# A change to a kernel

A Trainium2 kernel in raw Bass. Each change is traced through the code before it is run; then its result is given, and at the end why.

## The inputs

From the reference program:

~~~python
D_MODEL = 1024
BATCH = 1
SEQ = 512
DEPTH = 2
DEC_BATCH = 8
DEC_SEQ = 1
PAST_LEN = 2048
PAGE_SIZE = 128
N_MIXERS = 2
N_GMLP = (DEPTH + 1) // 2
N_ATT = DEPTH // 2
CHUNK = 128
GMLP_WIDTH = 2 * D_MODEL
GMLP_GROUPS = 8
GMLP_GROUP_DIM = GMLP_WIDTH // GMLP_GROUPS
N_HEADS = 16
HEAD_DIM = D_MODEL // N_HEADS
N_KV_HEADS = 4
GROUP = N_HEADS // N_KV_HEADS
IDX_HEADS = 8
IDX_DIM = 64
TOPK_MAX = 256
Q_BLOCK = 128
ROPE_THETA = 10000.0
IDX_SCALE = (IDX_DIM ** -0.5) * (IDX_HEADS ** -0.5)
ATT_SIZES = (N_HEADS * HEAD_DIM, N_KV_HEADS * HEAD_DIM, N_KV_HEADS * HEAD_DIM,
             IDX_HEADS * IDX_DIM, IDX_DIM, IDX_HEADS)
ATT_PROJ = sum(ATT_SIZES)
PEER_HEADS = 8
N_KEYS = 128
N_EXPERTS = N_KEYS * N_KEYS
PEER_TOPK = 16
PEER_KEY_DIM = 256
PEER_HALF = PEER_KEY_DIM // 2
PEER_BLOCK = 128
EPS = 1e-6
kernel_name = "gmlp_dsa_peer_hybrid_step"
~~~

The reference program's inputs, by name, type and shape:

~~~text
x_prompt: float32 [1, 512, 1024]
x_sample: float32 [8, 1, 1024]
cache_k: float32 [1, 160, 128, 4, 64]
cache_v: float32 [1, 160, 128, 4, 64]
cache_idx_k: float32 [1, 160, 128, 64]
page_table: int32 [8, 16]
norm_mix_g: float32 [2, 1024]
norm_ffn_g: float32 [2, 1024]
gmlp_w_in: float32 [1, 1024, 4096]
gmlp_v_g: float32 [1, 2048]
gmlp_w_s: float32 [1, 8, 128, 128]
gmlp_b_s: float32 [1, 8, 128]
gmlp_w_out: float32 [1, 2048, 1024]
att_w_in: float32 [1, 1024, 2120]
att_q_norm_g: float32 [1, 64]
att_k_norm_g: float32 [1, 64]
att_idx_k_norm_g: float32 [1, 64]
att_w_out: float32 [1, 1024, 1024]
peer_w_q: float32 [2, 1024, 2048]
peer_sub_k1: float32 [2, 128, 128]
peer_sub_k2: float32 [2, 128, 128]
peer_u: float32 [2, 16384, 1024]
peer_v: float32 [2, 16384, 1024]
~~~

## The kernel

This version passes the check below. Parts that the changes do not touch are left out, as marked.

~~~python
import math
from contextlib import ExitStack
import numpy as np
import concourse.bass as bass
from concourse import mybir
F32 = mybir.dt.float32
F32R = mybir.dt.float32r
BF16 = mybir.dt.bfloat16
U32 = mybir.dt.uint32
I32 = mybir.dt.int32
ALU = mybir.AluOpType
ACT = mybir.ActivationFunctionType
AX = mybir.AxisListType.X
P = 128
D = 1024
KC = D // P
TP, TS = 512, 8
T = TP + TS
HT = T // 2
NB = 5
BLOCK = [(b * P, P) for b in range(4)] + [(TP, TS)]
# ... lines 22 to 25 left out
NHEAD, NKV, HD, IH = 16, 4, 64, 8
# ... lines 27 to 31 left out
D0 = TP - ND
NSG = D0 // TG
NGR = NSG + 1
NDOT = NGR * TOPK
EDGE = 4
PAIRS = EDGE * TOPK + (TOPK - EDGE) * EDGE
NG = ND // TG
NDB = TP // P
SR = PH * TS
RB = 4
GRP = 8
LOW = -3.0e38
PHASES = [("v_in", VT), ("u_in", VT), ("w_out", VT), ("q0", HTN), ("s0", NK), ("y0", NK),
          ("att", 20), ("ao", 8), ("q1", HTN), ("s1", NK), ("y1", NK)]
BASE = {}
N_SLABS = 0
for _name, _n in PHASES:
    BASE[_name] = N_SLABS
    N_SLABS += _n
LEN = dict(PHASES)
DVE_TILES = {}
_t = 0
for _name, _n in PHASES:
    DVE_TILES[_name] = _t
    _t += {"w_out": 8, "s0": 0, "s1": 0}.get(_name, _n)
MIX_AFTER = [[]] * 6 + [[0], [1], [2, 3], [4, 5], [6, 7], [8, 9], [10, 11], [12, 13], [14], [15]]
ACT_TILES = {"s0": 0, "s1": NK}
class Count:
    def __init__(self):
        self.at = 0
    def up(self, by=1):
        self.at = self.at + by
        return by
OUTS = {"yT": (P, KC, T), "chunk_v": (TS, WIDTH), "kT": (HD, NKV, T), "vT": (P, 2, T), "kiT": (HD, T)}
TILES = [("ki", 0)] + [("qi", j) for j in range(4)] + [("k", j) for j in range(NKV // 2)] + [
# ... lines 67 to 72 stand in the diff
SK = PAST + 1
UNIT = 4
NU = PAGES // UNIT
UK = UNIT * P
IDX_SCALE = (HD ** -0.5) * (IH ** -0.5)
KEEP_P, KEEP_S = 128, 256
LANES = P // TS
ITEMS = 4 * NHEAD
DIGITS = 32 // 4 + 3
STEPS = NU * TS
OUT = -1.0e30
SP_SAMPLES = 5
DIGIT_AFTER = [min(3 * k + 5, STEPS - 1) for k in range(DIGITS)]
ROUNDS_FIRST = KEEP_P // 8 - DIGITS
VSLOTS, VPAGES = 3, 2
VSTEPS = PAGES // VPAGES
VSTAGES = 2 * VSTEPS
def build(nc, a, outs, layers=2):
    LAST_L = layers - 1
    stop_slab = N_SLABS if layers == 2 else BASE["att"]
    es = ExitStack()
    with es:
        def sem(name):
            return es.enter_context(nc.semaphore(name))
        START = 16512
        def at(name, shape, dt, offset):
            assert offset + int(np.prod(shape[1:])) * mybir.dt.size(dt) <= 212800, (name, offset)
            return nc.alloc_sbuf_tensor_at(name, shape, dt, offset=START + offset)
        place = [0]
        def sb(name, shape, dt=F32):
            t = at(name, shape, dt, place[0])
            place[0] += (int(np.prod(shape[1:])) * mybir.dt.size(dt) + 31) // 32 * 32
            return t
        x = sb("x", [P, KC, T])
        h_at = place[0]
        h_hi = sb("h_hi", [P, KC, T], F32R)
# ... lines 109 to 114 left out
        ident = sb("ident", [P, P])
# ... lines 116 to 217 left out
        y_hi = [take("y_hi0", [P, GRP, ND], F32R), h_hi]
# ... lines 219 to 259 left out
        oS_tok = at("oS_tok", [P, 4 * P], F32, qi_at + 3 * 2048)
        pT_s = again_take("pT_s", [P, PAGES, P])
# ... lines 262 to 268 left out
        e8 = take("e8", [P, TS])
# ... lines 270 to 282 left out
        pnew = take("pnew", [P, TS])
        pnewT = take("pnewT", [TS, P])
        oS = take("oS", [P, 8, TS])
        smx = take("smx", [P, 4])
        unit = [at(f"unit{r}", [P, UNIT, 2 * P], F32, raw_at + place_of * 4 * D) for r, place_of in enumerate((2, 3, 6, 7))]
        ik = at("ik", [P, NU, TS, UNIT, HD], F32, take.end)
        logits = take("logits", [P, SK])
        vquad = [take(f"vquad{r}", [P, 4, VPAGES, 2 * P]) for r in range(VSLOTS)]
        tableB = take("tableB", [P, TS * PAGES], I32)
        rstdA = take("rstdA", [P, T])
        rstd2 = take("rstd2", [P, T])
        pageP = at("pageP", [P, TS * PAGES], U32, ms_at)
        rowno = take("rowno", [P, 1])
        h_take = region(h_at)
        relu_s = h_take("relu_s", [HD, SK])
        score = h_take("score", [P, SK])
        behind = h_take("behind", [P, SK])
        wiB = h_take("wiB", [HD, TS, LANES])
        passed = h_take("passed", [P, SK], BF16)
        tied = at("tied", [P, SK], F32, h_at)
        assert h_take.end <= h_at + 2 * 4 * KC * T
        acc = es.enter_context(nc.psum_tensor("acc", [P, 2, 2, 512], F32))
        misc = es.enter_context(nc.psum_tensor("misc", [P, 4, 512], F32))
# ... lines 306 to 325 left out
        dve_step, act_step = sem("dve_step"), sem("act_step")
# ... lines 327 to 349 left out
        ik_loaded = [sem(f"ik_loaded{u}") for u in range(NU)]
        ik_loaded_act = [sem(f"ik_loaded_act{u}") for u in range(NU)]
        prep_done, prep_taken = sem("prep_done"), sem("prep_taken")
# ... lines 353 to 366 left out
        s_max_done, s_exp_done, s_prob_done = sem("s_max_done"), sem("s_exp_done"), sem("s_prob_done")
        s_ptr_done, s_pT_done = sem("s_ptr_done"), sem("s_pT_done")
        s_pv_done, oS_done = sem("s_pv_done"), sem("oS_done")
# ... lines 370 to 373 left out
        oS_tok_done, oS_turned = sem("oS_tok_done"), sem("oS_turned")
# ... lines 375 to 396 left out
        def _(sp):
# ... lines 398 to 404 left out
            sp.dma_start(ident[:], a["ident"]).then_inc(loaded, 16)
# ... lines 406 to 461 left out
            def page(b, u, j):
                at_page = b * PAGES + u * UNIT + j
                return sp.value_load(tableB[0:1, at_page:at_page + 1], min_val=0, max_val=NPOOL - 1)
            loads(4, BASE["s0"] + 4)
            def load_unit(k):
                u, b = divmod(k, TS)
                pages = [page(b, u, j) for j in range(UNIT)]
                sp.wait_ge(unit_used, k + 1)
                for j in range(UNIT):
                    sp.dma_start(unit[k % 4][:, j, :], a["ck"][bass.ds(pages[j], 1)].squeeze(0)).then_inc(
                        unit_loaded[k % 4], 16)
            def load_index_keys(u):
                for b in range(SP_SAMPLES):
                    for j in range(UNIT):
# ... lines 476 to 486 left out
            if layers == 2:
                sp.wait_ge(att_loaded, 16 * N_ATT)
                for u in range(NU - 1):
# ... lines 490 to 495 left out
                load_index_keys(NU - 1)
# ... lines 497 to 508 left out
                for s in range(VSLOTS, VSTAGES):
# ... lines 510 to 513 left out
        def _(pe):
# ... lines 515 to 549 left out
            hh = lambda c: h_hi[:, c, :]
# ... lines 551 to 554 left out
            def turn_v_tile(n, par):
                for b, (t0, w) in enumerate(BLOCK):
                    last = pe.transpose(misc[0:w, 2 * par + b // 4, (b % 4) * P:(b % 4 + 1) * P],
                                        vT[:, par, t0:t0 + w], ident[:])
# ... lines 559 to 618 left out
            def peer(l):
                base = BASE[f"s{l}"]
                done = [0]
                h_dense = lambda c: h_hi[:, c, D0:TP]
                l_dense = lambda c: h_lo[:, c, D0:TP]
# ... lines 624 to 656 left out
                def group_h(g):
# ... lines 658 to 661 left out
                    for c in range(KC):
                        last = pe.transpose(acc[0:n, 1, c // 4, (c % 4) * P:(c % 4 + 1) * P], hS[:, c, 0:n], ident[:])
# ... lines 664 to 670 left out
                for b, (t0, w) in enumerate(BLOCK[:NDB]):
# ... lines 672 to 688 left out
                    for k in range(3):
                        last = pe.transpose(misc[:, 2, k * P:(k + 1) * P],
                                            route[:, k].rearrange("p h k -> p (h k)"), ident[:])
# ... lines 692 to 722 left out
            def attention():
# ... lines 724 to 760 left out
                for b in range(4):
                    pe.transpose(misc[:, 2, b * IH:(b + 1) * IH], wiT[0:IH, b * P:(b + 1) * P], ident[0:IH, 0:IH])
                pe.matmul(misc[0:HD, 3, 0:TS], sel8[:], wiT[0:IH, TP:T], start=True, stop=True).then_inc(prep_done, 1)
# ... lines 764 to 771 left out
                for k in range(STEPS):
# ... lines 773 to 776 left out
                    if b == 0:
                        if u >= 2:
                            pe.wait_ge(s_relu_done, 2 * (u - 1))
                        pe.wait_ge(ik_loaded[u], 16 * UNIT * SP_SAMPLES)
                        pe.wait_ge(ik_loaded_act[u], 16 * UNIT * (TS - SP_SAMPLES))
                    for half in range(2):
                        rows = slice(half * HD, (half + 1) * HD)
                        last = pe.matmul((acc[0:HD, 1, u % 2, 0:UK // 2] if half == 0 else misc[0:HD, u % 2, 0:UK // 2]
                                          ).rearrange("p (j x) -> p j x", j=UNIT),
# ... lines 786 to 788 left out
                pe.wait_ge(s_relu_done, 2 * (NU - 1))
                for b in range(TS):
                    last = pe.matmul(acc[0:HD, 1, 0, 0:1], qiM[0:HD, b * HD:(b + 1) * HD], kiT[0:HD, TP + b:TP + b + 1],
                                     start=b == 0, stop=b == TS - 1)
                last.then_inc(ik_used, 1)
                pe.wait_ge(prep_taken, 1)
                for u in range(NU + 1):
                    n = UK if u < NU else 1
                    pe.wait_ge(s_relu_done, 2 * NU + 1)
                    if u >= 2:
                        pe.wait_ge(s_score_taken, u - 1)
                    pe.matmul(misc[:, u % 2, 0:n], wiB[:].rearrange("p b j -> p (b j)"),
                              relu_s[:, u * UK:u * UK + n], start=True, stop=True).then_inc(s_score_done, 1)
                pe.wait_ge(qM_ready, 1)
                pe.wait_ge(s_score_taken, NU + 1)
                for k in range(STEPS):
                    u, b = divmod(k, TS)
                    if b == 0 and u >= 2:
                        pe.wait_ge(s_log_taken, u - 1)
                    pe.wait_ge(unit_loaded[k % 4], 16 * UNIT * (k // 4 + 1))
                    for p in range(2):
                        last = pe.matmul(misc[:, 2 + u % 2, :].rearrange("p (j x) -> p j x", j=UNIT),
                                         qM[:, p, b * P:(b + 1) * P], unit[k % 4][:, :, p * P:(p + 1) * P],
                                         start=b == 0 and p == 0, stop=b == TS - 1 and p == 1)
                    last.then_inc(unit_used, 1)
                    for d in range(DIGITS):
                        if DIGIT_AFTER[d] == k:
                            pe.wait_ge(hit_ready, d + 1)
                            pe.matmul(misc[:, 0, 0:1], lane_sum[:], hit[:], start=True, stop=True).then_inc(digit_done, 1)
                pe.wait_ge(s_log_taken, NU - 1)
                for b in range(TS):
                    for p in range(2):
                        last = pe.matmul(misc[:, 2, 0:1], qM[:, p, b * P:(b + 1) * P], knew[:, p, b:b + 1],
                                         start=b == 0 and p == 0, stop=b == TS - 1 and p == 1)
                last.then_inc(s_new_done, 1)
                pe.wait_ge(s_log_taken, NU + 1)
                pe.wait_ge(relu_done, 3 * IH)
                for j in range(2):
                    for b, (t0, w) in enumerate(BLOCK):
# ... lines 828 to 844 stand in the diff
                    out = [misc[b * 32:b * 32 + 32, 2, half * 2 * P:(half + 1) * 2 * P] for b in range(4)]
                    rows = [slice((4 * half + b) // 2 * 32, (4 * half + b) // 2 * 32 + 32) for b in range(4)]
                    if j == 0:
                        pe.wait_ge(vquad_loaded[slot], 16 * 4 * (s // VSLOTS + 1))
                    else:
                        pe.wait_ge(vquad_gathered[slot], 16 * 4 * (s // VSLOTS + 1))
                    for b in range(4):
                        last = pe.matmul(out[b], pT_s[:, step * VPAGES + j, rows[b]], vquad[slot][:, b, j, :],
                                         start=step == 0 and j == 0, stop=False)
                    if j == VPAGES - 1:
                        last.then_inc(vquad_used, 1)
                    if step == VSTEPS - 1 and j == VPAGES - 1:
                        for b in range(4):
                            last = pe.matmul(out[b], pnewT[:, rows[b]], v_tok[0:TS, 4, :], start=False, stop=True)
                        if half:
                            last.then_inc(s_pv_done, 1)
                def log_of(i):
                    b, h = divmod(i, NHEAD)
                    p0 = (h % 2) * HD
                    pe.matmul(log_bank[i % 3][:, 0:(b + 1) * P], qA[p0:p0 + HD, h // 2, b * P:(b + 1) * P],
                              kT2[p0:p0 + HD, h // 4, 0:(b + 1) * P], start=True, stop=True).then_inc(log_done, 1)
                def turn(i):
                    b, h = divmod(i, NHEAD)
                    pe.wait_ge(exp_done, i + 1)
                    if i >= 2:
                        pe.wait_ge(pT_done, i - 1)
                    if b and h in (1, 2):
                        pe.wait_ge(oT_lo, 2 * b)
                    for k in range(b + 1):
                        last = pe.transpose(acc[:, 1, i % 2, k * P:(k + 1) * P], prob[i % 5][:, k * P:(k + 1) * P],
                                            ident[:])
                    last.then_inc(ptr_done, 1)
                def pv(i):
                    b, h = divmod(i, NHEAD)
                    pe.wait_ge(pT_done, i + 1)
                    if i >= 2:
                        pe.wait_ge(o_done, i - 1)
                    for k in range(b + 1):
                        last = pe.matmul(misc[:, i % 2, 0:HD], probT[i % 2][:, k, :],
                                         v_tok[:, k, (h // 4) * HD:(h // 4 + 1) * HD], start=k == 0, stop=k == b)
                    last.then_inc(pv_done, 1)
                def block_output(b):
                    pe.wait_ge(o_done, NHEAD * (b + 1))
                    pe.wait_ge(pT_done, min(NHEAD * (b + 1) + 1, ITEMS))
                    for k in range(8):
                        last = pe.transpose(acc[:, 1, k // 4, (k % 4) * P:(k % 4 + 1) * P], o_tok[:, k * P:(k + 1) * P],
# ... lines 891 to 898 stand in the diff
                        if i >= 2:
                            pe.wait_ge(log_taken, i - 1)
                        log_of(i)
                        log_of(i + 1)
                    if 3 <= i < ITEMS + 3:
# ... lines 904 to 915 stand in the diff
            pe.wait_ge(h_lo_done, KC)
            peer(0)
            if layers == 2:
                attention()
                linear("ao")
                linear("q1", 3)
                pe.wait_ge(h_lo_done, 2 * KC)
                peer(1)
        @block.scalar
        def _(act):
            step = Count()
            for par in range(2):
                act.sem_inc(act_stored[par], 16)
                act.sem_inc(gate_stored[par], 16)
            def split(q, r, first=False):
                act.wait_ge(raw_loaded[r], q * 16 + 16)
                if not first:
                    act.wait_ge(slab_done, q * 4 + (r - 3))
                act.activation(w_hi[r][:], raw[r][:], ACT.Copy).then_inc(hi_done, 1)
            def ahead(q, r, last=False, first=False):
                if not last:
                    split(q + 1 if r >= 2 else q, (r + 2) % 4, first)
            def square(k, c):
                act.activation(sq[:, c, :], x[:, c, :], ACT.Square).then_inc(sq_done, 1)
            def gained(k, c):
                act.activation((h_hi if k in (0, 2) else xg_hi)[:, c, :], x[:, c, :], ACT.Copy,
                               scale=gains[:, k, c:c + 1]).then_inc(xg_hi_done, 1)
            def root(k):
                act.wait_ge(sumsq_done, k + 1)
                act.activation(rms[:].rearrange("p (h t) -> p h t", h=2), misc[:, 0:2, 0:HT], ACT.Sqrt, bias=eps,
                               scale=1.0 / D).then_inc(rms_done, 1)
            def normed(k, c):
                act.wait_ge(hf_done, k // 2 * KC + c + 1)
                act.activation(h_hi[:, c, :], sq[:, c, :], ACT.Copy).then_inc(h_hi_done, 1)
            def queries(l, k):
# ... lines 951 to 968 left out
            def v_steps(q, first):
                for r in range(4):
# ... lines 971 to 973 left out
                    if not (first and r == 0):
# ... lines 975 to 977 left out
                        act.activation(vtok_tile(m, 0, 4), misc[:, 2 * par, :].rearrange("p (b f) -> p b f", b=4),
                                       ACT.Copy)
                        act.activation(vtok_tile(m, 4, 5), misc[0:TS, 2 * par + 1, 0:P].unsqueeze(1),
                                       ACT.Copy).then_inc(vtok_done, 1)
# ... lines 982 to 989 left out
            act.activation(vtok_tile(VT - 1, 0, 4), misc[:, 2, :].rearrange("p (b f) -> p b f", b=4), ACT.Copy)
            act.activation(vtok_tile(VT - 1, 4, 5), misc[0:TS, 3, 0:P].unsqueeze(1), ACT.Copy).then_inc(vtok_done, 1)
# ... lines 992 to 1006 left out
            for f in range(VT):
# ... lines 1008 to 1012 left out
                act.activation(g_hi[:, f, :], u[:, f, :], ACT.Copy).then_inc(g_hi_done, 1)
# ... lines 1014 to 1030 left out
            def peer(l):
# ... lines 1032 to 1047 left out
                def take_gates(half, cpar, hpar, w=HG):
                    for q in range(2):
                        act.wait_ge(gate_mm, half * 2 + q + 1)
                        t0 = hpar * HG + q * 4
                        act.activation(gout[cpar][:, :, t0:t0 + 4].rearrange("p i t -> p t i"),
                                       misc[:, q, :].rearrange("p (t i) -> p t i", t=4),
                                       ACT.Copy).then_inc(gate_taken, 1)
# ... lines 1055 to 1070 left out
                def hi_part(j, c, par):
                    act.wait_ge(y_mult, j * GRP + (W0 + c + 1))
                    act.activation(y_hi[par][:, c, 0:ND], abuf[par][:, c, :], ACT.Copy).then_inc(y_hi_done, 1)
                act.wait_ge(s_sc_done, l + 1)
                act.activation(scS[0:SR], acc[0:SR, 0, 1, 0:2 * P].rearrange("p (s i) -> p s i", s=2),
                               ACT.Copy).then_inc(s_sc_taken, 1)
                for b, (t0, w) in enumerate(BLOCK[:NDB]):
                    B = l * NDB + b
                    for j in range(4):
                        act.wait_ge(score_done, 4 * B + j + 1)
                        act.activation(sc[:, 4 * j:4 * j + 4, :].rearrange("p k i -> p (k i)"),
                                       misc[:, j, :], ACT.Copy).then_inc(score_taken, 1)
# ... lines 1083 to 1099 left out
                    act.activation(idxT[:, :, lo - D0:t0 + P - D0],
                                   misc[:, 2, 0:2 * P].rearrange("p (k t) -> p k t", k=2)[:, :, lo - t0:P],
                                   ACT.Copy).then_inc(act_step, step.up())
                    act.wait_ge(act_step, step.at)
                    act.activation(gateT[:, lo - D0:t0 + P - D0], misc[:, 2, 2 * P + lo - t0:3 * P], ACT.Copy).then_inc(
# ... lines 1105 to 1119 left out
                def group_out(g):
# ... lines 1121 to 1125 left out
                    act.activation(v_out[0:n].rearrange("p (k d) -> p k d", k=2), v_sum, ACT.Copy).then_inc(v_out_done, 1)
# ... lines 1127 to 1155 left out
            def attention():
# ... lines 1157 to 1166 left out
                def page(b, u, j):
                    return act.value_load(tableB[0:1, b * PAGES + u * UNIT + j:b * PAGES + u * UNIT + j + 1], min_val=0,
                                          max_val=NPOOL - 1)
                def load_unit(k):
                    u, b = divmod(k, TS)
                    pages = [page(b, u, j) for j in range(UNIT)]
                    act.wait_ge(unit_used, k + 1)
                    for j in range(UNIT):
                        act.dma_start(unit[k % 4][:, j, :], a["ck"][bass.ds(pages[j], 1)].squeeze(0)).then_inc(
                            unit_loaded[k % 4], 16)
                def load_index_keys(s):
                    u, b = s // 4, SP_SAMPLES + s % 4
                    if b < TS:
                        for j in range(UNIT):
# ... lines 1181 to 1183 left out
                for s in range(NT):
# ... lines 1185 to 1189 left out
                    if 1 <= s < 1 + 4 * NU:
# ... lines 1191 to 1203 left out
                def take_index(u):
                    if u < NU:
                        n = UK
                        keys = relu_s[:, u * UK:u * UK + n].rearrange("p (j h x) -> p j h x", j=UNIT, h=2)
                        act.activation(keys[:, :, 0], acc[0:HD, 1, u % 2, 0:UK // 2].rearrange(
                            "p (j x) -> p j x", j=UNIT), ACT.Relu).then_inc(s_relu_done, 1)
                        act.activation(keys[:, :, 1], misc[0:HD, u % 2, 0:UK // 2].rearrange(
                            "p (j x) -> p j x", j=UNIT), ACT.Relu).then_inc(s_relu_done, 1)
                    else:
                        act.activation(relu_s[:, PAST:SK], acc[0:HD, 1, 0, 0:1], ACT.Relu).then_inc(s_relu_done, 1)
                def take_logits(u, n):
                    act.activation(logits[:, u * UK:u * UK + n], misc[:, 2 + (u % 2), 0:n], ACT.Copy).then_inc(
                        s_log_taken, 1)
                act.wait_ge(slab_done, base + NT)
                act.dma_start(behind[:], a["behind"].partition_broadcast(P)).then_inc(behind_loaded, 16)
                for k in range(STEPS):
                    if k < 3 * IH:
                        n = (2 + k // IH) * P
                        act.wait_ge(idx_done, k + 1)
                        if k >= 2:
                            act.wait_ge(idx_added, k - 1)
                        act.activation(relu[k % 2][:, 0:n], acc[:, 0, k % 2, 0:n], ACT.Relu).then_inc(relu_done, 1)
                    if k % TS == TS - 1:
                        act.wait_ge(ik_used, k + 1)
                        take_index(k // TS)
                act.wait_ge(ik_used, STEPS + 1)
                take_index(NU)
                for u in range(NU + 1):
                    n = UK if u < NU else 1
                    act.wait_ge(s_score_done, u + 1)
                    act.activation(score[:, u * UK:u * UK + n], misc[:, u % 2, 0:n], ACT.Copy).then_inc(s_score_taken, 1)
                act.sem_inc(hi_done, ATT_SLABS - NT)
                for r in range(2):
                    split(BASE["ao"] // 4, r)
                for k in range(STEPS):
                    if k % TS == TS - 1:
                        act.wait_ge(unit_used, 4 + k + 1)
                        take_logits(k // TS, UK)
                    if k % 2 == 0 and 2 <= k and k + 3 < STEPS:
                        load_unit(k + 3)
                act.wait_ge(s_new_done, 1)
                take_logits(NU, 1)
                act.wait_ge(prep_done, 2)
                act.activation(v_tok[:, 0:4, :].rearrange("p b (j f) -> p j b f", j=2),
                               misc[:, 2:4, :].rearrange("p j (b f) -> p j b f", b=4), ACT.Copy).then_inc(act_step,
                                                                                                          step.up())
                act.activation(v_tok[0:TS, 4, :], acc[0:TS, 0, 0, 0:2 * P], ACT.Copy).then_inc(prep_taken, 1)
# ... lines 1251 to 1263 stand in the diff
                    act.wait_ge(log_taken, i + 1)
                    act.activation(prob[i % 5][:, 0:n], prob[i % 5][:, 0:n], ACT.Exp, bias=nmx[:, i:i + 1],
                                   scale=-1.0, accum_out=psums[:, i:i + 1]).then_inc(exp_done, 1)
                def take_turned(i):
                    b = i // NHEAD
                    act.wait_ge(ptr_done, i + 1)
                    if i >= 2:
                        act.wait_ge(pv_done, i - 1)
# ... lines 1272 to 1279 stand in the diff
                                           acc[:, 1, k, :].rearrange("p (k t) -> p k t", t=P), ACT.Copy).then_inc(
                                oT_hi, 1)
                    if 3 <= i < ITEMS + 3:
# ... lines 1283 to 1305 stand in the diff
                        act.wait_ge(acc_free_dve, DVE_TILES["ao"] + s - 2 + 3)
                        gained(3, s - 2)
                        square(3, s - 2)
                for c in range(6, KC):
                    act.wait_ge(acc_free_dve, DVE_TILES["ao"] + c + 3)
                    gained(3, c)
                    square(3, c)
            peer(0)
            if layers == 2:
                act.wait_ge(acc_free_dve, DVE_TILES["att"] - 2 + 3)
                square(2, 6)
                act.wait_ge(acc_free_dve, DVE_TILES["att"] + 2)
                for c in range(KC):
                    gained(2, c)
                square(2, KC - 1)
                attention()
                queries(1, 3)
                peer(1)
        @block.vector
        def _(dve):
            step = Count()
            dve.sem_inc(acc_free_dve, 2)
            dve.sem_inc(acc_free_act, 2)
            dve.sem_inc(gate_taken, 2)
            dve.sem_inc(unit_used, 4)
            def root(k, out):
                dve.wait_ge(rms_done, k + 1)
                dve.reciprocal(out, rms[:]).then_inc(rstd_done, 1)
                dve.wait_ge(rstd_done, k + 1)
            def gained(k, c):
                dve.wait_ge(xg_hi_done, k * KC + c + 1)
                hi, lo = (h_hi, h_lo) if k in (0, 2) else (xg_hi, xg_lo)
                dve.scalar_tensor_tensor(lo[:, c, :], x[:, c, :], gains[:, k, c:c + 1], hi[:, c, :].bitcast(F32),
                                         ALU.mult, ALU.subtract).then_inc(xg_lo_done, 1)
            def normed(k, c):
                dve.scalar_tensor_tensor(sq[:, c, :], x[:, c, :], gains[:, k, c:c + 1], rstd[:], ALU.mult,
                                         ALU.mult).then_inc(hf_done, 1)
            def normed_low(k, c):
                dve.wait_ge(h_hi_done, k // 2 * KC + c + 1)
                dve.tensor_tensor(h_lo[:, c, :], sq[:, c, :], h_hi[:, c, :].bitcast(F32),
# ... lines 1346 to 1390 left out
            dve.reciprocal(vrstd[:, 0:4], vrms[:, 0:4]).then_inc(vrstd_done, 1)
            dve.reciprocal(vrstd[0:TS, 4:5], vrms[0:TS, 4:5]).then_inc(vrstd_done, 1)
# ... lines 1393 to 1398 left out
            def mixed(f):
# ... lines 1400 to 1403 left out
                dve.tensor_tensor(mixb[:, par, 0:TP].rearrange("p (b t) -> p b t", b=4),
                                  misc[:, 2 * par, :].rearrange("p (b t) -> p b t", b=4),
                                  mbias[:, g, :].unsqueeze(1).to_broadcast([P, 4, P]), ALU.add).then_inc(mix_added, 1)
                dve.tensor_scalar(mixb[:, par, TP:T], misc[:, 2 * par + 1, 0:TS], mbias[:, g, 0:1], None,
# ... lines 1408 to 1508 left out
            def shares(w, heads, out, total):
                dve.tensor_reduce(total[0:w, 0], out[0:w, 2], AX, ALU.add).then_inc(dve_step, step.up())
                dve.wait_ge(dve_step, step.at)
                dve.reciprocal(total[0:w, 1], total[0:w, 0]).then_inc(dve_step, step.up())
# ... lines 1513 to 1536 left out
            def group_rows(l, g):
                if g:
                    dve.wait_ge(h_rows_done, l * NGR + g)
                w, t0 = (TG, (g - 1) * TG) if g else (TS, TP)
                each = [P, KC, PH, w]
                dve.tensor_tensor(hS[:, :, 0:PH * w].rearrange("p c (h t) -> p c h t", h=PH),
                                  h_hi[:, :, t0:t0 + w].bitcast(F32).unsqueeze(2).to_broadcast(each),
# ... lines 1544 to 1572 left out
            def group_add(l, g):
                dve.wait_ge(s_y_done, l * NGR + g + 1)
                t0, w = ((g - 1) * TG, TG) if g else (TP, TS)
# ... lines 1576 to 1587 left out
            def peer(l):
# ... lines 1589 to 1595 left out
                dve.tensor_copy(qS[:].rearrange("p s (h t) -> p s h t", h=PH),
                                qT[:, :, TP:T].rearrange("p (h s) t -> p s h t", s=2)).then_inc(qS_done, 1)
# ... lines 1598 to 1602 left out
                for b in range(NDB):
# ... lines 1604 to 1615 left out
                    while done[0] < last_dot:
# ... lines 1617 to 1658 left out
                for n in range(NK):
# ... lines 1660 to 1673 left out
                    dve.tensor_tensor(x[:, c, D0:TP], x[:, c, D0:TP], acc[:, 0, c % 2, 0:ND],
# ... lines 1675 to 1680 left out
            def attention():
# ... lines 1682 to 1695 left out
                def after(s):
# ... lines 1697 to 1710 left out
                    if kind in NORMED:
# ... lines 1712 to 1714 left out
                        dve.reciprocal(r[:], r[:]).then_inc(rrms_done, 1)
# ... lines 1716 to 1756 left out
                for half in range(2):
                    for odd in range(2):
                        dve.tensor_copy(qi_rows[half * HD:(half + 1) * HD, :, odd:8:2],
                                        qiT[odd * HD:(odd + 1) * HD, :, TP:T].rearrange("d i b -> d b i")).then_inc(
# ... lines 1761 to 1771 left out
                dve.sem_inc(prep_taken, 1)
                dve.wait_ge(qM_clear, 1)
                for h in range(NHEAD):
                    p, kk, odd = h // 8, h // 4 % 2, h % 2
                    dve.tensor_copy(diag(qM[:, p, :], P + 16)[kk * HD:(kk + 1) * HD, :, h],
                                    qA[odd * HD:(odd + 1) * HD, h // 2, TP:T]).then_inc(dve_step, step.up())
                for p in range(2):
                    for kk in range(2):
                        dve.tensor_copy(knew[kk * HD:(kk + 1) * HD, p, :],
                                        kT2[kk * HD:(kk + 1) * HD, 2 * p + kk, TP:T]).then_inc(dve_step, step.up())
# ... lines 1782 to 1800 left out
                def search():
# ... lines 1802 to 1804 left out
                    dve.wait_ge(s_score_taken, NU + 1)
# ... lines 1806 to 1825 left out
                    ordered(dve.tensor_scalar(need[:], count[:], -1.0, float(KEEP_S), ALU.mult, ALU.add))
                    for k in range(3):
                        ordered(dve.tensor_tensor(limit[:].bitcast(F32), cutoff[:, 1:2], lane_step[:, k:k + 1],
                                                  ALU.add))
                        trials(tied[:], limit[:].bitcast(F32), need[:], 8 + k)
                        ordered(dve.scalar_tensor_tensor(cutoff[:, 1:2], misc[:, 0, 0:1], float(LANES ** (2 - k)),
                                                         cutoff[:, 1:2], ALU.mult, ALU.add))
                    ordered(dve.scalar_tensor_tensor(score[:], tied[:], cutoff[:, 1:2], score[:], ALU.is_ge, ALU.add))
                    ordered(dve.tensor_scalar(score[:], score[:], 0.0, OUT, ALU.is_equal, ALU.mult))
                for i in range(3 * IH):
                    b, h = 1 + i // IH, i % IH
                    n = (b + 1) * P
                    dve.wait_ge(relu_done, i + 1)
                    if h:
                        dve.wait_ge(idx_added, i)
                        dve.scalar_tensor_tensor(idxs[:, b, 0:n], relu[i % 2][:, 0:n], wi_tok[:, b, h:h + 1],
                                                 idxs[:, b, 0:n], ALU.mult, ALU.add).then_inc(idx_added, 1)
                    else:
                        dve.tensor_scalar(idxs[:, b, 0:n], relu[i % 2][:, 0:n], wi_tok[:, b, h:h + 1], None,
                                          ALU.mult).then_inc(idx_added, 1)
                dve.wait_ge(idx_added, 3 * IH)
                for b in range(1, 4):
                    diagonal = idxs[:, b, b * P:(b + 1) * P]
                    dve.tensor_tensor(diagonal, diagonal, cbias[:], ALU.add).then_inc(dve_step, step.up())
                dve.wait_ge(dve_step, step.at)
                dve.tensor_copy(idxs[:, 0, 0:P], cbias[:]).then_inc(dve_step, step.up())
                for _ in range(ROUNDS_FIRST):
                    select_round()
                search()
                dve.wait_ge(s_log_taken, NU + 1)
                dve.tensor_tensor_reduce(out=logits[:], in0=logits[:], in1=score[:], scale=1.0, scalar=LOW,
                                         op0=ALU.add, op1=ALU.max, accum_out=smx[:, 0:1]).then_inc(
                    dve_step, step.up())
                dve.wait_ge(dve_step, step.at)
                dve.tensor_scalar(smx[:, 1:2], smx[:, 0:1], -(HD ** -0.5), None, ALU.mult).then_inc(s_max_done, 1)
# ... lines 1861 to 1872 stand in the diff
                    dve.wait_ge(log_done, i + 1)
                    if i >= 5:
                        dve.wait_ge(ptr_done, i - 4)
                    dve.tensor_tensor_reduce(out=prob[i % 5][:, 0:n], in0=log_bank[i % 3][:, 0:n], in1=idxs[:, b, 0:n],
                                             scale=-(HD ** -0.5), scalar=-LOW, op0=ALU.add, op1=ALU.min,
                                             accum_out=nmx[:, i:i + 1]).then_inc(log_taken, 1)
                def output(i):
                    b, h = divmod(i, NHEAD)
                    if b and h == 0:
                        dve.wait_ge(oT_done, 2 * b)
                    if i % 2 == 0:
                        dve.wait_ge(exp_done, i + 2)
                        dve.reciprocal(rinv[:, i:i + 2], psums[:, i:i + 2]).then_inc(dve_step, step.up())
                        dve.wait_ge(dve_step, step.at)
                    dve.wait_ge(pv_done, i + 1)
# ... lines 1888 to 1893 stand in the diff
                            dve.wait_ge(oT_hi, 2 * b + k + 1)
                            part = h_hi[:, 4 * k:4 * k + 4, b * P:(b + 1) * P]
                            dve.tensor_tensor(h_lo[:, 4 * k:4 * k + 4, b * P:(b + 1) * P],
                                              acc[:, 1, k, :].rearrange("p (k t) -> p k t", t=P), part.bitcast(F32),
                                              ALU.subtract).then_inc(oT_lo, 1)
                    if i < ITEMS:
                        biased(i)
                    if 4 <= i < ITEMS + 4:
                        output(i - 4)
                dve.wait_ge(oS_done, 1)
                dve.tensor_tensor(h_lo[:, :, TP:T], oS[:], h_hi[:, :, TP:T].bitcast(F32), ALU.subtract).then_inc(
                    oS_done, 1)
                for m in range(8):
                    dve.wait_ge(slab_done, BASE["ao"] + m + 1)
                    dve.tensor_tensor(halves(x[:, m, :]), halves(x[:, m, :]), acc[:, m % 2, :, 0:HT], ALU.add).then_inc(
                        acc_free_dve, 1)
                    dve.wait_ge(acc_free_dve, DVE_TILES["ao"] + m + 3)
                    if m:
                        gained(3, m - 1)
                    if m > 1:
                        add_square(3, m - 1)
                gained(3, KC - 1)
                add_square(3, KC - 1)
            n_traw = [0]
            peer(0)
            if layers == 2:
                dve.wait_ge(acc_free_dve, DVE_TILES["att"] + 2)
                attention()
                peer(1)
        @block.gpsimd
        def _(pool):
            def split(q, r):
                pool.wait_ge(hi_done, q * 4 + (r + 1))
                pool.tensor_tensor(w_lo[r][:], raw[r][:], w_hi[r][:].bitcast(F32), ALU.subtract).then_inc(
                    lo_done, 1)
# ... lines 1929 to 1941 left out
            def peer(l):
# ... lines 1943 to 1964 left out
                for n in range(2 * NK):
# ... lines 1966 to 1969 left out
                    while fetched < OPS and FETCH_AT[fetched] <= n:
# ... lines 1971 to 1975 left out
            if layers == 2:
                pool.wait_ge(acc_free_dve, DVE_TILES["att"] + 2)
                for dst, src in ((cosT, "cos"), (sinT, "sin"), (rot, "rot"), (headones, "headones"), (again, "again"),
                                 (cbias, "cbias"), (sel8, "sel8"), (e64, "e64"), (e8, "e8"), (lanes, "lanes"),
# ... lines 1980 to 2025 left out
                for s in range(VSTAGES):
# ... lines 2027 to 2029 left out
                    for b in range(4):
                        k = (4 * half + b) * PAGES + step * VPAGES + 1
# ... lines 2032 to 2052 left out
def rotary():
# ... lines 2054 to 2056 left out
    pos = np.concatenate([np.arange(TP), np.full(TS, PAST)]).astype(f)
# ... lines 2058 to 2062 left out
def layout(i, layers=2):
# ... lines 2064 to 2079 left out
    arrays = {
        "slabs": np.concatenate(slabs, 0),
        "xT": xs.T.reshape(KC, P, T).transpose(1, 0, 2),
        "ident": np.eye(P, dtype=f),
# ... lines 2084 to 2099 left out
    if layers == 2:
# ... lines 2101 to 2112 left out
        arrays |= {
# ... lines 2114 to 2119 left out
            "e8": own.astype(f), "lanes": lanes, "behind": np.arange(SK, 0, -1).astype(f),
# ... lines 2121 to 2129 left out
def kernel(**inputs):
# ... lines 2131 to 2143 left out
    return (y[None, :TP], y[TP:, None], k[None, None, :TP], v[None, None, :TP], ki[None, None, :TP],
            k[None, TP:, None], v[None, TP:, None], ki[None, TP:, None], r["chunk_v_out"][None, :, None])
~~~

## The check

Each version is built for the chip and then run in the instruction-level simulator with its race detector on. The run must end, and the outputs must be finite and agree with the reference within bounds. A version can fail by a data race, a semaphore race, a deadlock, NaN or inf, wrong values, a read of memory that it has not written, or a refusal by the build. The simulator fills memory that was never written with NaN and refuses most reads of bytes that still belong to an earlier tile. The race detector takes semaphore waits and drains, with what follows from them, as order. Queue order serves between TensorE's matmuls and transposes, except in the row-tile case below; on another engine it does not order a compute instruction's write after an earlier compute instruction's read, whatever the distance. It also counts as data races, when nothing orders them, two engines on one PSUM bank and 32-partition quadrant, reads included; two matmuls from different row tiles of one tiling mode into one bank and quadrant; and two Pool instructions in which different Q7 cores both read or both write the same 16 partitions, the cores being counted from each operand's start partition. A wait on an engine's compute instruction covers its earlier compute instructions. Most reads of SBUF or PSUM bytes last written under another tensor's name are refused, padding included.

## Change 1, to the kernel above

~~~diff
--- before.py
+++ after.py
@@ -67,6 +67,7 @@
     ("q", j) for j in range(8)] + [("v", j) for j in range(2)]
 NT = 17
 ATT_SLABS = 20
+S_NORMAL, S_TURN, S_FIRST, S_OUT = 2, 4, 9, 60
 NORMED = {"ki": 2, "k": 1, "q": 0}
 ROPED = {"ki", "k", "q", "qi"}
 PAST, PAGES, NPOOL = 2048, 16, 160
@@ -828,17 +829,17 @@
                         bank = misc[0:w, 2 + j, b * P:(b + 1) * P] if b < 4 else acc[0:w, 0, 0, j * P:(j + 1) * P]
                         last = pe.transpose(bank, vA[:, j, t0:t0 + w], ident[:])
                 last.then_inc(prep_done, 1)
-                pe.wait_ge(prep_taken, 2)
-                pe.wait_ge(s_prob_done, 2)
-                for k in range(NU):
-                    if k >= 2:
-                        pe.wait_ge(s_pT_done, k - 1)
-                    for j in range(UNIT):
-                        g = k * UNIT + j
-                        last = pe.transpose(misc[:, 2 + k % 2, j * P:(j + 1) * P], logits[:, g * P:(g + 1) * P], ident[:])
+                def s_turn(k):
+                    pe.wait_ge(s_prob_done, 2)
+                    if k:
+                        pe.wait_ge(s_pT_done, k)
+                    if k < NU:
+                        for j in range(UNIT):
+                            g = k * UNIT + j
+                            last = pe.transpose(misc[:, 2, j * P:(j + 1) * P], logits[:, g * P:(g + 1) * P], ident[:])
+                    else:
+                        last = pe.transpose(misc[0:TS, 2, 0:P], pnew[:], ident[:])
                     last.then_inc(s_ptr_done, 1)
-                pe.wait_ge(s_pT_done, NU - 1)
-                pe.transpose(misc[0:TS, 2, 0:P], pnew[:], ident[:]).then_inc(s_ptr_done, 1)
                 def s_values(s, j):
                     half, step = divmod(s, VSTEPS)
                     slot = s % VSLOTS
@@ -891,8 +892,16 @@
                                             ident[:])
                         if k % 4 == 3:
                             last.then_inc(oT_done, 1)
-                pe.wait_ge(s_pT_done, NU + 1)
+                pe.wait_ge(prep_taken, 2)
+                s_next = 0
                 for i in range(ITEMS + 5):
+                    if 0 <= i - S_TURN <= NU:
+                        s_turn(i - S_TURN)
+                    if i == S_OUT:
+                        pe.wait_ge(oS_tok_done, 1)
+                        for c in range(4):
+                            last = pe.transpose(misc[:, 2, c * P:(c + 1) * P], oS_tok[:, c * P:(c + 1) * P], ident[:])
+                        last.then_inc(oS_turned, 1)
                     if i >= NHEAD + 4 and (i - 4) % NHEAD == 0:
                         block_output((i - 4) // NHEAD - 1)
                     if i % 2 == 0 and i < ITEMS:
@@ -904,12 +913,11 @@
                         turn(i - 3)
                     if 4 <= i < ITEMS + 4:
                         pv(i - 4)
-                    if i % 2 == 1 and i < ITEMS:
-                        s_values(i // 4, i // 2 % 2)
-                pe.wait_ge(oS_tok_done, 1)
-                for c in range(4):
-                    last = pe.transpose(misc[:, 3, c * P:(c + 1) * P], oS_tok[:, c * P:(c + 1) * P], ident[:])
-                last.then_inc(oS_turned, 1)
+                    while S_FIRST < i and s_next < min(2 * VSTAGES, (i - S_FIRST) * 2 * VSTAGES // (S_OUT - 4 - S_FIRST)):
+                        if s_next == 0:
+                            pe.wait_ge(s_pT_done, NU + 1)
+                        s_values(s_next // 2, s_next % 2)
+                        s_next += 1
                 pe.wait_ge(oT_lo, 8)
                 pe.wait_ge(oS_done, 2)
             linear("q0", 1)
@@ -1251,13 +1259,32 @@
                 act.wait_ge(s_max_done, 1)
                 act.activation(logits[:], logits[:], ACT.Exp, bias=smx[:, 1:2], scale=HD ** -0.5,
                                accum_out=smx[:, 2:3]).then_inc(s_exp_done, 1)
-                for k in range(NU + 1):
+                def s_turned(k):
                     act.wait_ge(s_ptr_done, k + 1)
                     if k < NU:
-                        act.activation(pT_s[:, 4 * k:4 * k + 4, :], misc[:, 2 + k % 2, :].rearrange(
+                        act.activation(pT_s[:, 4 * k:4 * k + 4, :], misc[:, 2, :].rearrange(
                             "p (k t) -> p k t", t=P), ACT.Copy).then_inc(s_pT_done, 1)
                     else:
                         act.activation(pnewT[:], misc[0:TS, 2, 0:P], ACT.Copy).then_inc(s_pT_done, 1)
+                def s_gathered():
+                    act.wait_ge(s_pv_done, 1)
+                    act.activation(oS_tok[:], misc[:, 2, :], ACT.Copy).then_inc(oS_tok_done, 1)
+                def s_outputs():
+                    act.wait_ge(oS_turned, 1)
+                    for g in range(2):
+                        for p in range(2):
+                            turned = misc[:, 2, (2 * g + p) * P:(2 * g + p + 1) * P].rearrange(
+                                "d (q r h) -> d h q r", q=4, r=2)
+                            for kk in range(2):
+                                for odd in range(2):
+                                    for r in range(2):
+                                        h0 = 8 * p + 4 * kk + odd
+                                        act.activation(
+                                            oS[odd * HD:(odd + 1) * HD, 4 * p + 2 * kk:4 * p + 2 * kk + 2, 4 * g + r:4 * g + 4:2],
+                                            turned[kk * HD:(kk + 1) * HD, h0:h0 + 3:2, r::2, r], ACT.Copy).then_inc(
+                                            act_step, step.up())
+                    act.wait_ge(act_step, step.at)
+                    act.activation(h_hi[:, :, TP:T], oS[:], ACT.Copy).then_inc(oS_done, 1)
                 def exp_of(i):
                     b = i // NHEAD
                     n = (b + 1) * P
@@ -1272,8 +1299,14 @@
                     act.activation(probT[i % 2][:, 0:b + 1, :], acc[:, 1, i % 2, 0:(b + 1) * P].rearrange(
                         "p (k t) -> p k t", t=P), ACT.Copy).then_inc(pT_done, 1)
                 for i in range(ITEMS + 5):
+                    if 0 <= i - S_TURN <= NU:
+                        s_turned(i - S_TURN)
+                    if i == S_OUT - 2:
+                        s_gathered()
                     if i >= NHEAD + 4 and (i - 4) % NHEAD == 0:
                         b = (i - 4) // NHEAD - 1
+                        if b == 3:
+                            s_outputs()
                         for k in range(2):
                             act.wait_ge(oT_done, 2 * b + k + 1)
                             act.activation(h_hi[:, 4 * k:4 * k + 4, b * P:(b + 1) * P],
@@ -1283,23 +1316,6 @@
                         take_turned(i - 3)
                     if i < ITEMS:
                         exp_of(i)
-                act.wait_ge(s_pv_done, 1)
-                act.activation(oS_tok[:], misc[:, 2, :], ACT.Copy).then_inc(oS_tok_done, 1)
-                act.wait_ge(oS_turned, 1)
-                for g in range(2):
-                    for p in range(2):
-                        turned = misc[:, 3, (2 * g + p) * P:(2 * g + p + 1) * P].rearrange(
-                            "d (q r h) -> d h q r", q=4, r=2)
-                        for kk in range(2):
-                            for odd in range(2):
-                                for r in range(2):
-                                    h0 = 8 * p + 4 * kk + odd
-                                    act.activation(
-                                        oS[odd * HD:(odd + 1) * HD, 4 * p + 2 * kk:4 * p + 2 * kk + 2, 4 * g + r:4 * g + 4:2],
-                                        turned[kk * HD:(kk + 1) * HD, h0:h0 + 3:2, r::2, r], ACT.Copy).then_inc(
-                                        act_step, step.up())
-                act.wait_ge(act_step, step.at)
-                act.activation(h_hi[:, :, TP:T], oS[:], ACT.Copy).then_inc(oS_done, 1)
                 for s in range(8):
                     ahead(BASE["ao"] // 4 + s // 4, s % 4)
                     if s >= 2:
@@ -1861,12 +1877,13 @@
                 for b in range(1, 4):
                     keys = idxs[:, b, 0:(b + 1) * P]
                     dve.tensor_scalar(keys, keys, LOW, OUT, ALU.not_equal, ALU.mult).then_inc(dve_step, step.up())
-                dve.wait_ge(s_exp_done, 1)
-                dve.reciprocal(smx[:, 3:4], smx[:, 2:3]).then_inc(dve_step, step.up())
-                dve.wait_ge(dve_step, step.at)
-                dve.tensor_scalar(logits[:], logits[:], smx[:, 3:4], None, ALU.mult).then_inc(s_prob_done, 1)
-                dve.wait_ge(s_prob_done, 1)
-                dve.tensor_scalar(pnew[:], e8[:], logits[:, PAST:SK], None, ALU.mult).then_inc(s_prob_done, 1)
+                def s_normal():
+                    dve.wait_ge(s_exp_done, 1)
+                    dve.reciprocal(smx[:, 3:4], smx[:, 2:3]).then_inc(dve_step, step.up())
+                    dve.wait_ge(dve_step, step.at)
+                    dve.tensor_scalar(logits[:], logits[:], smx[:, 3:4], None, ALU.mult).then_inc(s_prob_done, 1)
+                    dve.wait_ge(s_prob_done, 1)
+                    dve.tensor_scalar(pnew[:], e8[:], logits[:, PAST:SK], None, ALU.mult).then_inc(s_prob_done, 1)
                 def biased(i):
                     b = i // NHEAD
                     n = (b + 1) * P
@@ -1888,6 +1905,8 @@
                     dve.tensor_scalar(o_tok[:, h * HD:(h + 1) * HD], misc[:, i % 2, 0:HD],
                                       rinv[:, i:i + 1], None, ALU.mult).then_inc(o_done, 1)
                 for i in range(ITEMS + 5):
+                    if i == S_NORMAL:
+                        s_normal()
                     if i >= NHEAD + 4 and (i - 4) % NHEAD == 0:
                         b = (i - 4) // NHEAD - 1
                         for k in range(2):
~~~

### Trace

**Step 1. The hunks.**
- Constants: `S_NORMAL, S_TURN, S_FIRST, S_OUT = 2, 4, 9, 60`.
- PE: the block turning `logits` becomes `s_turn(k)`. It uses only `misc` bank 2 (before, 2 and 3) and semaphores `s_prob_done`, `s_pT_done`, `s_ptr_done`.
- PE loop: `prep_taken` 2 replaces `s_pT_done` 5 before the loop. `s_turn` runs at i = 4..8, the `oS_tok` transposes at i = 60 into bank 2, and `s_values` by a quota.
- ACT: `s_turned`, `s_gathered` and `s_outputs` become functions, called at i = 4..8, 58 and 68. The tail block after the loop goes.
- DVE: normalisation of `logits` becomes `s_normal`, called at i = 2.

**Step 2. Constants by hand.** PAGES = 16, UNIT = 4, so NU = 4. VSTEPS = 8, VSTAGES = 16, so 32 `s_values` calls. ITEMS = 64 and the loops run i = 0..68. The quota is (i-9)*32//47: i = 10 gives 0, i = 11 gives 1, i = 33 gives 16, i = 55 gives 31, i = 56 gives 32. At most one call falls in each trip. `s_next // 2` goes 0..15 and `s_next % 2` gives j, so each (s, j) is visited once in the old order. `s_pv_done` is raised once, at s = 15, j = 1, in trip 56.

**Step 3. Does the first log matmul meet a live bank?** Before, `s_pT_done` 5 stood before the loop. `log_bank`'s definition is left out. The printed PSUM is eight banks: `acc[:, 1, *]` serves `turn`, `misc` 0 and 1 serve `pv`, `misc` 2 serves the values inside the old loop. That leaves `acc[:, 0, 0]`, `acc[:, 0, 1]` and `misc` 3 for three log banks. Their last readers are the ReLU copies of `acc[:, 0, *]` (`relu_done` 3*IH was waited for), `take_logits` (`s_log_taken` NU + 1 was waited for) and the `v_tok` copies of `misc[:, 2:4]` and `acc[0:TS, 0, 0]`. The second `v_tok` copy raises `prep_taken` to 2, DVE having given the first count, and a wait on it covers the earlier ACT copy. All readers are finished.

**Step 4. Bank 2 over time.** `s_turn(0)` follows `prep_taken` 2. `s_turn(k)` waits `s_pT_done >= k`, so the copy of turn k-1 is over before the single bank is rewritten: k = 1 waits 1, k = 4 waits 4. `s_turned(k)` waits `s_ptr_done >= k + 1`. The first value matmul waits `s_pT_done` 5, after the `pnewT` copy. `s_gathered` waits `s_pv_done` 1. PE overwrites the bank at i = 60 only after `oS_tok_done` 1. `s_outputs` reads after `oS_turned`, and PE's next use of the bank follows `oS_done` 2. Bank 2 therefore never has a writer beside a reader. The dropped bank 3 use is consistent: with `log_bank` there, transposing into it within the loop would have collided.

**Step 5. Accumulation flags.** Could a transpose fall between the value matmuls and clear their written-bits? The Trainium skill's PSUM page says a first matmul clears the whole 2 KiB bank on its quadrants. Bank 2's transposes are at trips 4..8 and at 60; the values run in trips 11..56. The other matmuls of those trips go to other banks. Half 1 starts at s = 8, after half 0 has stopped, so clearing bits leaves half 0's data. Nothing is lost.

**Step 6. Deadlock across the three loops.**
- Trips 0..3: PE issues logs 0 and 1, then 2 and 3 with `log_taken >= 1`. DVE does `biased(0)`, `biased(1)`, then `s_normal`, which waits `s_exp_done`. ACT's exponent of `logits` stands before ACT's loop and waits `s_max_done`, raised before DVE's loop. No cycle.
- Trip 4: PE waits `s_prob_done` 2, raised by DVE in trip 2. ACT waits `s_ptr_done` 1 from the start of PE's trip 4. PE reaches it after `turn(0)`, which wants `exp_done` 1 from ACT's trip 0.
- Trip 5: PE waits `s_pT_done` 1, at the start of ACT's trip 4. Between them PE's `turn(1)` wants `exp_done` 2 and `pv(0)` wants `pT_done` 1, both from ACT's trip 3 or sooner.
- Trip 8 repeats the pattern, and the wait for 5 at i = 11 (quota zero at 10) follows ACT's trip 8.
- Trip 58: ACT waits for PE's trip 56. PE's trips to 56 need `exp_done` up to 54, already given. PE's trip 57 also needs nothing beyond ACT's trip 57.
- Trip 60: PE waits for ACT's trip 58. Trip 68: ACT waits `oS_turned` from PE's trip 60. Then it waits `oT_done`, from PE's trip 68, which needs `o_done` 64 and `pT_done` 64 only.

The value loads depend on `vquad_used` as printed in part; their other waits are left out and are unchanged. The chain advances.

**Step 7. Did a removed wait order a DVE operand?** The three `not_equal` instructions on `idxs[:, 1..3]` raise `dve_step` without a wait, and the old reciprocal's wait covered them. Now `biased(0)` and `biased(1)` precede that wait. Both have b = 0 and read `idxs[:, 0, 0:P]`, last written by `dve.tensor_copy(idxs[:, 0, 0:P], cbias[:])`; the later `dve.wait_ge(dve_step, step.at)` before `smx[:, 1:2]` covers it. `idxs[:, 1]` is first read at i = 16, after the wait inside `s_normal` at i = 2, whose `step.at` includes the three. The suspicion closes on that wait.

**Step 8. Counters made at call time.** `step.up()` and `step.at` run where the functions are called, in issue order, so `output(0)` at i = 4 counts after `s_normal`. `s_outputs` counts 16 more on ACT at trip 68, before its own wait. `s_normal` waits `s_prob_done` 1 before reading the scaled last column of `logits`.

**Step 9. New lifetimes in SBUF.** `logits` and `pnew` now live until trip 8 while `prob`, `nmx`, `psums`, `probT` and `o_tok` are being written. `logits` and `pnew` are `take` allocations; where `prob` and the others lie is left out. `pT_s` was already live through the loop. `oS_tok`, at `qi_at + 3 * 2048` and 2048 bytes, is now written at trip 58 rather than after the loop. Whether a `prob` or `probT` slot lies on it is left out. The printed lines show no overlap, and none is assumed.

**Step 10. Writes to `h_hi` and the outputs.** `h_hi[:, :, TP:T]` is written at trip 68, disjoint from the block columns 0:512. DVE's `h_lo` tail waits `oS_done` 1 and raises it to 2, for which PE waits. The `score` and `tied` overlays are dead before `s_max_done`. The 16 output copies read the same columns as before, with bank 2 for 3, and fill all of `oS`. Operands are legal: ACT reads PSUM and writes SBUF.

**Step 11. Weighing.** No fault was found in waits, banks or counts. The riskiest new access is the single-bank turn of `logits`, closed by `pe.wait_ge(s_pT_done, k)`; next is the earlier `oS_tok` write, whose neighbours are unseen. The forecast is a pass, with an unseen overlay as the remaining doubt.

Verdict before the run: it passes the check (chance of passing: 77 in 100).

### Result

The version passed the check. It also gave the right result on a Trainium2 chip.

## Why change 1 passed

A near version failed with a data race:

~~~text
PsumBankConflict: PSUM bank conflict (core 0): Activation READ(misc) and the earlier PE WRITE(misc) both use PSUM bank 6, partitions 0-31, and nothing orders them: the earlier instruction is PE instruction #11072 and engine Activation is only synchronized with PE instructions through #11070.
Prior Instruction I-15045 :  PE Matmult out=[dt.float32@misc_set+1408:[[2048, 128], [1, 128]]] in=[dt.float32@ident_65_set:[[128, 128], [1, 128]], dt.float32@logits_217_set+384:[[2049, 128], [1, 128]]] start_tensor_calc=True stop_tensor_calc=True is_transpose=True tile_size=(128, 128) tile_position=(0, 0)  update:S[s_ptr_done]++1
[cut]
~~~

From that version to this one (the hunks that bear on the fault; 4 others are left out):

~~~diff
--- before.py
+++ after.py
@@ -830,16 +830,15 @@
                         last = pe.transpose(bank, vA[:, j, t0:t0 + w], ident[:])
                 last.then_inc(prep_done, 1)
-                def s_turn():
+                def s_turn(k):
                     pe.wait_ge(s_prob_done, 2)
-                    for k in range(PAGES // 2):
-                        if k >= 2:
-                            pe.wait_ge(s_pT_done, k - 1)
-                        for j in range(2):
-                            g = 2 * k + j
-                            last = pe.transpose(misc[:, 2, (2 * (k % 2) + j) * P:(2 * (k % 2) + j + 1) * P],
-                                                logits[:, g * P:(g + 1) * P], ident[:])
-                        last.then_inc(s_ptr_done, 1)
-                    pe.wait_ge(s_pT_done, PAGES // 2 - 1)
-                    pe.transpose(misc[0:TS, 2, 0:P], pnew[:], ident[:]).then_inc(s_ptr_done, 1)
+                    if k:
+                        pe.wait_ge(s_pT_done, k)
+                    if k < NU:
+                        for j in range(UNIT):
+                            g = k * UNIT + j
+                            last = pe.transpose(misc[:, 2, j * P:(j + 1) * P], logits[:, g * P:(g + 1) * P], ident[:])
+                    else:
+                        last = pe.transpose(misc[0:TS, 2, 0:P], pnew[:], ident[:])
+                    last.then_inc(s_ptr_done, 1)
                 def s_values(s, j):
                     half, step = divmod(s, VSTEPS)
@@ -1261,11 +1260,11 @@
                 act.activation(logits[:], logits[:], ACT.Exp, bias=smx[:, 1:2], scale=HD ** -0.5,
                                accum_out=smx[:, 2:3]).then_inc(s_exp_done, 1)
-                def s_turned():
-                    for k in range(PAGES // 2):
-                        act.wait_ge(s_ptr_done, k + 1)
-                        act.activation(pT_s[:, 2 * k:2 * k + 2, :], misc[:, 2, k % 2 * 2 * P:(k % 2 + 1) * 2 * P].rearrange(
+                def s_turned(k):
+                    act.wait_ge(s_ptr_done, k + 1)
+                    if k < NU:
+                        act.activation(pT_s[:, 4 * k:4 * k + 4, :], misc[:, 2, :].rearrange(
                             "p (k t) -> p k t", t=P), ACT.Copy).then_inc(s_pT_done, 1)
-                    act.wait_ge(s_ptr_done, PAGES // 2 + 1)
-                    act.activation(pnewT[:], misc[0:TS, 2, 0:P], ACT.Copy).then_inc(s_pT_done, 1)
+                    else:
+                        act.activation(pnewT[:], misc[0:TS, 2, 0:P], ACT.Copy).then_inc(s_pT_done, 1)
                 def s_gathered():
                     act.wait_ge(s_pv_done, 1)
~~~

The likeliest place to break was turning `logits` through one PSUM bank. The kernel before change 1 alternated `misc[:, 2 + k % 2, ...]`, so the looser `pe.wait_ge(s_pT_done, k - 1)` let PE fill one bank while ACT read the other. Change 1 keeps only bank 2, and `if k: pe.wait_ge(s_pT_done, k)` makes PE wait for the copy of turn k-1 before rewriting it.

The near version shows what that prevents. It alternated halves of bank 2 with `(2 * (k % 2) + j) * P` and waited only from `k >= 2`. The printed PE write at `misc_set+1408` is bank 2 of `misc` (1024) plus column 384, and `logits` +384 is g = 3, so k = 1, j = 1. It had no `s_pT_done` wait. ACT, ordered only through #11070, was likely reading columns 0 to 255 of turn 0. The columns are disjoint, but the bank and quadrant are the same.

The message calls that a bank conflict. The Trainium skill's PSUM page agrees: two engines on one bank and quadrant collide even at disjoint columns. The near version on a chip was not run.

The spacing also holds: turns at trips 4 to 8, values at 11 to 56 behind `pe.wait_ge(s_pT_done, NU + 1)`, gather at 58, transposes at 60.

The trace in hindsight. Step 4 decided it, tracing `s_pT_done >= k` over the single bank; step 6 showed that the wait causes no cycle. Step 8 is false in "counts 16 more on ACT": the loops over g, p, kk, odd and r make 2*2*2*2*2 = 32 copies. Step 10 repeats it in "The 16 output copies"; 32 copies of 64 x 2 x 2 elements fill the 8192 of `oS`. Neither changes the verdict, since `step.at` counts them itself. Step 3 inferred `log_bank` from a left-out definition, and step 9 left the place of `prob` and `probT` open. The pass found no conflict or foreign read there in the simulator; the right chip result is a separate observation. The placements stay unprinted.

To carry over. When a double-buffered PSUM turn is squeezed into one bank, check that the writer waits for the immediately preceding copy: disjoint halves of one bank do not keep two engines apart.
